# A change to a kernel

A Trainium2 kernel in raw Bass. Each change is traced through the code before it is run; then its result is given, and at the end why.

## The inputs

From the reference program:

~~~python
D_MODEL = 2048
BATCH = 1
SEQ = 256
DEPTH = 1
DEC_BATCH = 8
DEC_SEQ = 4
PAST_LEN = 2048
PAGE_SIZE = 128
MIX_A = D_MODEL // 2
MIX_B = D_MODEL - MIX_A
A_HEAD = 64
A_HEADS = MIX_A // A_HEAD
A_DECAY_RANK = 64
A_ICL_RANK = 64
A_GATE_RANK = 128
A_GN_EPS = A_HEAD * 1e-5
B_HEADS = 4
B_DV = MIX_B // B_HEADS
B_DQK = B_DV // 2
B_CONV = 4
B_CHUNK = 64
PEER_HEADS = 8
PEER_NKEYS = 128
PEER_NEXP = PEER_NKEYS * PEER_NKEYS
PEER_DKEY = 256
PEER_TOPK = 16
PEER_BLOCK = 128
NORM_EPS = 1e-6
A_SHIFT_COLS = 3 * MIX_A + A_DECAY_RANK + A_ICL_RANK + A_GATE_RANK
B_QK_COLS = 2 * B_HEADS * B_DQK
B_REST_COLS = 2 * MIX_B + 2 * B_HEADS
N_IN = A_SHIFT_COLS + B_QK_COLS + B_REST_COLS
A_SPLITS = (MIX_A, 2 * MIX_A, 3 * MIX_A, 3 * MIX_A + A_DECAY_RANK, 3 * MIX_A + A_DECAY_RANK + A_ICL_RANK)
B_SPLITS = (MIX_B, 2 * MIX_B, 2 * MIX_B + B_HEADS)
kernel_name = 'hybrid_rwkv7_mlstm_peer_step'
~~~

The reference program's inputs, by name, type and shape:

~~~text
x_prompt: float32 [1, 256, 2048]
x_sample: float32 [8, 4, 2048]
c_prompt: float32 [1, 2048]
c_sample: float32 [8, 2048]
state_rwkv_shift: float32 [1, 8, 3328]
state_rwkv_wkv: float32 [1, 8, 16, 64, 64]
state_mlstm_conv: float32 [1, 8, 3, 1024]
state_mlstm_C: float32 [1, 8, 4, 128, 256]
state_mlstm_n: float32 [1, 8, 4, 128]
state_mlstm_m: float32 [1, 8, 4]
w_ada: float32 [1, 2048, 12288]
b_ada: float32 [1, 12288]
norm_mix_g: float32 [1, 2048]
w_in: float32 [1, 2048, 6408]
a_mu: float32 [1, 3328]
a_w0: float32 [1, 1024]
a_w2: float32 [1, 64, 1024]
a_a0: float32 [1, 1024]
a_a2: float32 [1, 64, 1024]
a_g2: float32 [1, 128, 1024]
a_kk: float32 [1, 1024]
a_ka: float32 [1, 1024]
a_rk: float32 [1, 16, 64]
a_lnw: float32 [1, 1024]
a_lnb: float32 [1, 1024]
b_conv_w: float32 [1, 4, 1024]
b_conv_b: float32 [1, 1024]
b_ig_bias: float32 [1, 4]
b_fg_bias: float32 [1, 4]
b_norm_g: float32 [1, 1024]
w_out: float32 [1, 2048, 2048]
norm_ffn_g: float32 [1, 2048]
peer_wq: float32 [1, 2048, 2048]
peer_keys: float32 [1, 2, 8, 128, 128]
peer_u: float32 [1, 16384, 2048]
peer_v: float32 [1, 16384, 2048]
w_ada_final: float32 [2048, 4096]
b_ada_final: float32 [4096]
norm_final_g: float32 [2048]
~~~

## The kernel

This version passes the check below. Parts that the changes do not touch are left out, as marked.

~~~python
import math
from contextlib import ExitStack
import numpy as np
import concourse.bass as bass
from concourse import mybir
F32 = mybir.dt.float32
F32R = mybir.dt.float32r
U32 = mybir.dt.uint32
ALU = mybir.AluOpType
ACT = mybir.ActivationFunctionType
AX = mybir.AxisListType
P = 128
D = 2048
KT = D // P
TP, NB, TS = 256, 8, 4
SM = NB * TS
N = TP + SM
NS = NB + 1
MIX = D // 2
MT = MIX // P
AH, AHD = 16, 64
SHIFT = 3 * MIX + 256
AT = SHIFT // P
BH, DQK, DV = 4, 128, 256
CONV = 4
L = 64
# ... lines 27 to 29 left out
PH, NK, TOPK = 8, 128, 16
NEG = -3.0e38
def columns(sizes):
    at, out = 0, {}
# ... lines 34 to 38 left out
LEVELS = 6
# ... lines 40 to 46 left out
ARENA = 53208
RING_SLOTS = 4
M_CST0 = 0
M_MODS = M_CST0 + CST0_N
# ... lines 51 to 54 left out
M_SILC = M_CST1 + (CST1_N + 7) // 8 * 8
AUX, AUX_N = columns([("n0", NB * BH), ("m0", NB), ("conv", MT * NB * 3), ("shift", AT * NB), ("wg", KT * 36),
                      ("w2", MIX), ("a2", MIX), ("g2", MIX)])
M_AUX = M_SILC + KT * 32
M_ADAS = M_AUX + (AUX_N + 7) // 8 * 8
M_YMIX = M_ADAS + D
M_H = M_YMIX + KT * N
M_Q = M_H + KT * N
QUARTER = NK // 4
# ... lines 64 to 66 left out
M_ACTS = M_H2HI + KT * N
M_VACT = M_ACTS + 2 * QUARTER * N
M_PICKT = M_VACT + 8 * N
M_X1 = 45200
M_HOT = M_X1 + KT * N
# ... lines 72 to 75 left out
M_SMALL = M_HOT
# ... lines 77 to 84 left out
        at, n = cols[name]
# ... lines 86 to 115 left out
    at, n = CST1["sel"]
# ... lines 117 to 133 left out
    def link(self, ins):
        self.n = self.n + 1
        ins.then_inc(self.sem, 1)
        self.eng.wait_ge(self.sem, self.n)
def build(nc, T):
    ctx = ExitStack()
    with ctx:
        kept = ctx.enter_context(nc.sbuf_tensor("kept", [P, M_BASE], F32))
        staged = ctx.enter_context(nc.sbuf_tensor("staged", [P, ARENA - M_BASE], F32))
        ps = [ctx.enter_context(nc.psum_tensor(f"bank{i}", [P, 512], F32)) for i in range(8)]
        sems = {}
        def S(name):
            if name not in sems:
                sems[name] = ctx.enter_context(nc.semaphore(name))
            return sems[name]
        def words(at, *dims, rows=P, first=0):
            mem, at = (kept, at) if at < M_BASE else (staged, at - M_BASE)
            v = mem[first:first + rows, at:at + math.prod(dims)]
            if len(dims) > 1:
                names = "abcd"[:len(dims)]
                v = v.rearrange(f"p ({' '.join(names)}) -> p {' '.join(names)}", **dict(zip(names[1:], dims[1:])))
            return v
# ... lines 156 to 164 left out
        def over(v, axis, n):
            v = v.unsqueeze(axis)
            return v.broadcast_to([n if i == axis else d for i, d in enumerate(v.shape)])
        ident, ones, iota = cst0("ident"), cst0("ones"), cst0("iota")
        blk = cst1("blk")
        mods = words(M_MODS, 8, KT, NS)
        SH_A, SC_A, G_A, SH_C, SC_C, G_C, SH_F, SC_F = range(8)
# ... lines 172 to 227 left out
        za = ARENA - (2 * MT + 2) * N
# ... lines 229 to 234 left out
        b0 = M_Q + 2 * MT * N
# ... lines 236 to 246 left out
        HW = AH * AHD
        G = words(m1, AH, 5, L)
        m2 = m1 + 5 * AH * L
# ... lines 250 to 272 left out
        assert s0 + 1024 <= m2
        vm, SAm = words(m2, 4, NB, AHD), words(m2 + 2 * HW, 4, NB, AHD)
        G_s = words(M_AUX + AUX["a2"][0], 2, 2, 2, 2 * SM)
        Ti_s, Tt_s, X_s, mk_s = (words(M_AUX + AUX["a2"][0] + 4 * HS + e * HS, 4, SM) for e in range(4))
        SA_s = words(M_AUX + AUX["w2"][0], 4, AHD)
        Yt = words(M_AUX + AUX["w2"][0] + 256, 2, 2, AHD)
        h2 = words(M_H2, KT, N)
# ... lines 280 to 297 stand in the diff
        sc = words(m4, 3, GR, NK)
        rest = words(m4 + 3 * GR * NK, GR, NK)
        eq = words(m4 + 3 * GR * NK, PH * TOPK, TOPK)
        assert 4 * GR * NK <= QUARTER * N
        top = words(M_SMALL, GR, TOPK)
        topi = words(M_SMALL + 256, GR, TOPK)
        topf = words(M_SMALL + 512, GR, TOPK)
        posi = words(M_SMALL + 768, PH, TOPK)
        part = words(M_SMALL + 256, 2, PH, TOPK)
        partf = words(M_SMALL, 2, PH, TOPK)
        psum8 = words(M_SMALL + 896, 3, 2, PH)
# ... lines 309 to 323 left out
        base = nc.lookup_mloc(kept).addr
        assert nc.lookup_mloc(staged).addr == base + 4 * M_BASE
        def parts(name, at, *dims):
            t = nc.alloc_sbuf_tensor_at(name, [P, math.prod(dims)], F32R, offset=base + 4 * at)[:, :]
            if len(dims) > 1:
                names = "abcd"[:len(dims)]
                t = t.rearrange(f"p ({' '.join(names)}) -> p {' '.join(names)}", **dict(zip(names[1:], dims[1:])))
            return t
        ring_lo = parts("ring_lo", M_RING, RING_SLOTS, D)
        hi_front = [parts("hi_front0", q5, D), parts("hi_front1", M_ADAS, D)]
        hi_peer = parts("hi_peer", M_HI2, 2, D)
        h_hi, h_lo = parts("h_hi", q5 + D, KT, N), parts("h_lo", M_H, KT, N)
        assert q5 + D + KT * N <= za
        early = [words(q5 + D + KT * N + b * D, D) for b in range(2)]
        assert (q5 + D + KT * N) % 8 == 0 and q5 + D + KT * N + 2 * D <= za + MT * N
# ... lines 339 to 346 stand in the diff
            names = " ".join("xyz"[:len(v.shape) - 2])
            return v[..., TP:N].rearrange(f"p {names} (b t) -> p {names} b t", t=TS)
        ADA_TILES, Z_TILES = KT, 2 * AT - 2
        n_ada0 = 0
        n_z = n_ada0 + 2 * ADA_TILES
        n_ada1 = n_z + 50
        n_wo = n_ada1 + 4 * ADA_TILES
        n_q = n_wo + KT
        n_p = n_q + KT
        SEG = QUARTER
        segments = [("u", 0), ("u", 1), ("v", 0), ("u", 2), ("v", 1), ("u", 3), ("v", 2), ("v", 3)]
        n_end = n_p + len(segments) * SEG
        landed = [S(f"slot{i}_landed") for i in range(RING_SLOTS)]
        used = S("weights_used")
        def arrived(eng, n, i=0):
            eng.wait_ge(landed[n % RING_SLOTS], (i + (n // RING_SLOTS + 1)) * 16)
        def dense_index(n):
            return n - n_z if n < n_ada1 else n - n_wo + 50
        def acts_split_n(n):
            s = (n - n_p) // SEG
            return SEG * sum(what == "v" for what, _ in segments[:s]) + (n - n_p) % SEG
        def hi_slot(n):
            return hi_front[n % 2] if n < n_ada1 else hi_out[n % 2] if n < n_q else hi_peer[:, n % 2]
# ... lines 370 to 389 stand in the diff
        SPREAD_BANKS, GATE_BANKS, OUT_BANKS = (2, 3), (0, 1), (2, 3)
        STATE_BANKS = ((0, 1, 4, 5), (4, 5, 6, 7))
        x1_sum = ps[4]
        def y_at(kt):
            return (kt + MT) % KT
        def head_rows(f, n=8):
            return slice(64 + 32 * (f // 4), 64 + 32 * (f // 4) + n)
        PART = [slice(64 * e, 64 * e + 64) for e in range(2)]
        QUAD = [slice(32 * e, 32 * e + 32) for e in range(4)]
# ... lines 399 to 402 left out
        def t_sums(it, level, q, e):
            last = level == LEVELS - 1
# ... lines 405 to 426 left out
        def _(sp):
            def load(n, src, i=0, wait=True):
                if wait:
                    sp.wait_ge(used, i * RING_SLOTS + (n - RING_SLOTS + 1))
                sp.dma_start(ring[n % RING_SLOTS], src).then_inc(landed[n % RING_SLOTS], 16)
            def ada(j):
                part = ada_order[j]
                w, at = (T["w_ada"], part * D) if part < 6 else (T["w_adaf"], (part - 6) * D)
                for b in range(4):
                    for q in range(4):
                        n = ada_tile(j, b) + q
                        src = w[q * 512:(q + 1) * 512, at + b * 512:at + (b + 1) * 512]
                        if n >= RING_SLOTS:
                            sp.wait_ge(used, n - RING_SLOTS + 1)
                        sp.dma_start(ring[n % RING_SLOTS].rearrange("p (k c) -> p k c", k=4),
                                     src.rearrange("(k p) c -> p k c", p=P)).then_inc(landed[n % RING_SLOTS], 16)
            def tiles(n, src, count, at=0):
                with sp.Fori(0, count // RING_SLOTS) as i:
                    for j in range(RING_SLOTS):
                        load(n + j, src[bass.ds(i * RING_SLOTS + (at + j), 1)].rearrange("o p c -> (o p) c"), i)
            def load_gates(q, i, slot):
                sp.wait_ge(S("gates_applied"), i * 2 + (8 * (q - 1) + slot + 1))
                at = bass.ds(i * (2 * CHUNK * QUARTER) + slot * CHUNK * QUARTER, CHUNK * QUARTER)
                sp.dma_start(gates_in[slot], gates_dram[q - 1][:, at]).then_inc(S(f"gates_in{slot}"), 16)
# ... lines 451 to 453 left out
            def load_early(q, body, i=0):
                at = G_A * D + body * 512
                cols = slice(at, at + 512) if isinstance(i, int) else bass.ds(i * 512 + at, 512)
                if q >= 2 or body or not isinstance(i, int):
                    sp.wait_ge(S("early_used"), i * 4 + (4 * body + q - 1))
# ... lines 459 to 487 left out
            def load_out(j, i):
                load(n_wo + j, T["w_out"][bass.ds(i * RING_SLOTS + j, 1)].rearrange("o p c -> (o p) c"), i)
            with sp.Fori(0, 1) as i:
                for j in range(RING_SLOTS):
                    load_out(j, i)
            sp.wait_ge(S("wkv_sum"), 2)
            sp.dma_start(x1[:, 0:X_FRONT], T["x"][:, 0:X_FRONT]).then_inc(S("x_front"), 16)
# ... lines 495 to 505 stand in the diff
                if s == 3:
                    for slot in range(2):
                        sp.wait_ge(S(f"gates_stored{slot}"), 16 * (2 * GATE_BODIES + 1))
                if what == "u" and q < 2:
                    tiles(n0, T["peer_u"], SEG, q * QUARTER)
                elif what == "u":
                    with sp.Fori(0, SEG // 8) as i:
                        for j in range(8):
                            load(n0 + j, T["peer_u"][bass.ds(i * 8 + (q * QUARTER + j), 1)].rearrange("o p c -> (o p) c"),
# ... lines 515 to 517 left out
                else:
                    for half in range(2):
                        with sp.Fori(0, SEG // 16) as i:
                            for j in range(8):
# ... lines 522 to 524 left out
                                sp.wait_ge(used, i * 8 + (n - RING_SLOTS + 1))
                                sp.dma_start(ring[n % RING_SLOTS].rearrange("p (b d) -> p b d", b=2),
                                             src.rearrange("b a d -> a b d")).then_inc(landed[n % RING_SLOTS], 16)
                                if s == 6 and j % 4 == 3:
                                    load_gates(3, half * 2 + i, j // 4)
            sp.wait_ge(S("y_done"), 1)
            for b in range(4):
                sp.wait_ge(S("y_done_act"), sum(kt < 4 * b + 4 for kt in YN_ACT))
                sp.wait_ge(S("y_done_pool"), sum(kt < 4 * b + 4 for kt in YN_POOL))
                sp.dma_start(T["y"][:, 4 * b:4 * b + 4], yn[:, 4 * b:4 * b + 4]).then_inc(S("y_stored"), 16)
            sp.wait_ge(S("y_stored"), 64)
        @block.gpsimd
        def _(pool):
            for name, count in (("z_free", 2), ("zq_free", 2), ("zx_free", 2), ("out_free", 2), ("q_free", 2),
                                ("hot_done", 3), ("gelu_done", 4), ("gates_copied", 3), ("gates_stored0", 16),
                                ("gates_stored1", 16), ("g_mul", 3), ("x1_squared", 1), ("gates_applied", 2)):
                pool.sem_inc(S(name), count)
# ... lines 542 to 545 left out
            def lo(n, i=0):
                for at, c in enumerate(half_order(n)):
                    cols = slice(c * D // 2, (c + 1) * D // 2)
                    pool.wait_ge(S("hi_ready"), i * 8 + (2 * dense_index(n) + at + 1))
                    pool.tensor_tensor(ring_lo[:, n % RING_SLOTS, cols], ring[n % RING_SLOTS][:, cols],
                                       hi_slot(n)[:, cols].bitcast(F32), ALU.subtract).then_inc(S("lo_ready"), 1)
            def lo_tiles(n, count):
                with pool.Fori(0, count // RING_SLOTS) as i:
                    for j in range(RING_SLOTS):
                        lo(n + j, i)
# ... lines 556 to 558 left out
            pool.wait_ge(used, n_z + 50)
# ... lines 560 to 600 left out
            pool.wait_ge(S("masked_ready"), MASKS + 2)
            pool.wait_ge(S("tok_done"), GRAMS + 2)
            pool.tensor_tensor(vm, over(vtok_s2, 2, NB), over(over(cst1("seq"), 1, 4), 3, AHD), ALU.mult).then_inc(S("vm_ready"), 1)
            pool.wait_ge(S("rk_taken"), MT)
            pool.tensor_tensor(kf, kf, vf, ALU.mult).then_inc(S("bonus_ready"), 1)
            pool.wait_ge(S("state_step"), CH)
# ... lines 607 to 633 stand in the diff
            for at, kt in enumerate(LATE_SUMS):
                pool.wait_ge(S("squares"), 1 + KT + kt + 1)
                if at:
                    pool.wait_ge(S("late_sum"), at)
                pool.tensor_tensor(ysq[:, 0], ysq[:, 0], ysq[:, kt], ALU.add).then_inc(S("late_sum"), 1)
            pool.wait_ge(S("final_step"), 4)
            pool.tensor_tensor(yn[:, :, TP:N], yn[:, :, TP:N], over(xs3, 1, KT), ALU.mult).then_inc(S("final_step"), 1)
            pool.wait_ge(S("final_step"), 5)
            pool.tensor_tensor(samp(yn), samp(yn), over(mods[:, SH_F, :, 1:], 3, TS), ALU.add).then_inc(S("y_done"), 1)
            for kt in YN_POOL:
                pool.wait_ge(S("xn_ready"), KT + kt + 1)
# ... lines 645 to 647 left out
        def _(pe):
            def matmul(out, lhsT, rhs, start=True, stop=True):
                return pe.matmul(out, lhsT, rhs, start=start, stop=stop)
            def turn(out, in_):
                return pe.transpose(out, in_, ident[0:in_.shape[0], 0:in_.shape[0]])
            def norm_sum(sq, first, bank, parts, step=0):
                for kt in range(parts):
                    if kt == 0 or step:
                        pe.wait_ge(S("squares"), first + kt * step)
                    mm = matmul(ps[bank][:, 0:N], ones, sq[:, kt, :], kt == 0, kt == parts - 1)
                mm.then_inc(S("square_sum"), 1)
# ... lines 659 to 665 left out
            def ada_step(j, quarter, q):
# ... lines 667 to 679 left out
                mm.then_inc(used, 1)
# ... lines 681 to 695 left out
                mm.then_inc(S("early_used"), 1)
            def early_turn(i):
                pe.wait_ge(S("ada_copied"), i + 9)
                matmul(ps[7][:, bass.ds(i * (4 * NS), 4 * NS)], early_row, cst1("fold")).then_inc(S("ada_turned"), 1)
            def ada_more(count):
# ... lines 701 to 719 stand in the diff
                    elif split and kt % SPLITS[split][0] == 0:
                        pe.wait_ge(S("act_split"), SPLIT_BASE[split] + SPLITS[split][1] * (kt // SPLITS[split][0] + 1))
# ... lines 722 to 728 stand in the diff
                w = P if b < 2 else SM
                for q in range(3):
                    mm = turn(ps[4 + b][:, q * P:q * P + w], pick[0:w, b, q, :])
                mm.then_inc(S("picks_turned"), 1)
            pe.wait_ge(S("inputs_ready"), 1)
# ... lines 734 to 743 left out
            def gate_part(b):
                pe.wait_ge(S("act_split"), SPLIT_BASE["h"] + 5 * (b + 1))
# ... lines 746 to 822 left out
            def update(h, u, bank):
                pe.wait_ge(S("upd_used"), h * NS + (u - 3 if u >= 4 else 0))
                matmul(ps[bank][:, 0:DV], kwm[QUAD[u % 4], u // 4, :], vtok_s[QUAD[u % 4], h, 0:DV]).then_inc(S("upd_ready"), 1)
# ... lines 826 to 1139 left out
            def gate(i):
                f = HEAD_ORDER[i]
                if i >= 2:
                    pe.wait_ge(S("act_split"), SPLIT_BASE["y"] + 1 + i - 1)
                matmul(ps[GATE_BANKS[i % 2]][:, 0:N], aux("g2")[:, f * P:(f + 1) * P], low[:, 1, :]).then_inc(S("gate_sum"), 1)
            def spread(i):
# ... lines 1146 to 1148 left out
                matmul(ps[SPREAD_BANKS[i % 2]][:, 0:N], cst1("sel")[head_rows(f), (f % 4) * P:(f % 4 + 1) * P],
                       words(M_AUX, N, rows=8, first=head_rows(f).start)).then_inc(S("head_spread"), 1)
# ... lines 1151 to 1158 left out
                    gate(i)
                if 1 <= i <= 4:
                    new_states(1, 1, i - 1)
            pe.wait_ge(S("spread_used"), MT - 1)
            with pe.Fori(0, KT // 4) as i:
# ... lines 1164 to 1178 stand in the diff
                w = P if b < 2 else SM
                if b == 2:
                    pe.wait_ge(S("score_copied"), 1)
                for g in range(GR):
                    key = (g % 2) * PH + g // 2
                    mm = matmul(ps[4 * (b % 2) + g // 4][0:w, (g % 4) * NK:(g % 4 + 1) * NK], qT[:, g, b * P:b * P + w],
                                keys[:, key, :])
# ... lines 1186 to 1220 left out
            def v_tile(n, i, first, last, taken, gelus=None):
# ... lines 1222 to 1228 left out
                for dt, e in turns:
# ... lines 1230 to 1235 left out
                    cols = slice((e * 8 + dt) * P, (e * 8 + dt + 1) * P)
# ... lines 1237 to 1241 left out
                mm.then_inc(used, 1)
            def v_segment(s, q):
                n0 = n_p + s * SEG
                for half in range(2):
                    n = n0 + half * SEG // 2
                    before = 16 * q + 8 * half - 8
                    for j in range(4):
                        v_tile(n + j, 0, j == 0, False, before if before >= 0 else None,
                               min(q + 2, 4) * SEG if j == half == 0 and s < 7 else None)
                    with pe.Fori(1, 3) as i:
                        for j in range(4):
# ... lines 1253 to 1258 stand in the diff
                else:
                    pe.wait_ge(S("gates_copied"), 12 * GATE_BODIES + 3)
                    v_segment(s, q)
            pe.wait_ge(S("out_taken"), 57)
            pe.wait_ge(S("squares"), 1 + KT + KT - 1)
            matmul(ps[0][:, 0:N], ones, ysq[:, KT - 2, :], True, False)
            pe.wait_ge(S("late_sum"), len(LATE_SUMS))
            matmul(ps[0][:, 0:N], ones, ysq[:, 0, :], False, False)
            pe.wait_ge(S("squares"), 1 + KT + KT)
            matmul(ps[0][:, 0:N], ones, ysq[:, KT - 1, :], False, True).then_inc(S("square_sum"), 1)
        @block.scalar
        def _(act):
            chain = Chain(act, S("act_step"))
            eps = prm("eps", 0)
            def activate(out, in_, func, **kw):
                return act.activation(out, in_, func, **kw)
            def copy(out, in_):
                return act.activation(out, in_, ACT.Copy)
            def root(out, in_, scale, bias):
                return act.activation(out, in_, ACT.Sqrt, bias=bias, scale=scale)
            def norm_root(roots, c, bank):
                act.wait_ge(S("square_sum"), c)
                root(roots[:, 0, :], ps[bank][:, 0:N], 1.0 / D, eps).then_inc(S("norm_root"), 1)
            def ada_take(j, quarter):
                act.wait_ge(used, ada_tile(j, quarter) + 4)
                copy(adas[:, quarter * P:(quarter + 1) * P], ada_bank(j, quarter)[:, 0:P]).then_inc(S("ada_copied"), 1)
# ... lines 1285 to 1298 left out
            def early_take(i, first):
                act.wait_ge(S("early_used"), i * 4 + 4 * (first + 1))
                act.wait_ge(S("ada_turned"), i + (first + 5))
                copy(early_row, ps[6][:, 0:P]).then_inc(S("ada_copied"), 1)
            def hi(n, i=0):
                act.wait_ge(landed[n % RING_SLOTS], (i + (n // RING_SLOTS + 1)) * 16)
                if n >= n_z + 2:
                    act.wait_ge(used, i * 4 + (n - 1))
                for c in half_order(n):
                    cols = slice(c * D // 2, (c + 1) * D // 2)
                    copy(hi_slot(n)[:, cols], ring[n % RING_SLOTS][:, cols]).then_inc(S("hi_ready"), 1)
# ... lines 1310 to 1321 left out
            activate(csig, craw, ACT.Sigmoid).then_inc(S("cond_sig"), 1)
# ... lines 1323 to 1325 left out
            ins.then_inc(S("squares"), 1)
# ... lines 1327 to 1330 left out
            copy(wg_hi, aux("wg", KT, 36)).then_inc(S("act_hi"), 1)
            for b in range(4):
# ... lines 1333 to 1337 left out
                kts = slice(4 * b, 4 * b + 4)
# ... lines 1339 to 1341 left out
                act.wait_ge(S("inputs_ready"), 1 + 2 * b + 1)
                for kt in range(4 * b, 4 * b + 4):
                    activate(h_hi[:, kt, 0:TP], hT[:, kt, 0:TP], ACT.Identity, bias=mods[:, SH_A, kt, 0:1]
                             ).then_inc(S("act_hi"), 1)
                act.wait_ge(S("inputs_ready"), 1 + 2 * b + 2)
                copy(h_hi[:, kts, TP:N], hT[:, kts, TP:N]).then_inc(S("act_hi"), 1)
# ... lines 1348 to 1350 left out
            act.wait_ge(S("inputs_ready"), 11)
            with act.Fori(0, 2) as i:
                for j in range(4):
                    if j == 3:
                        early_take(i, 0)
                    act.wait_ge(used, i * 4 + (n_z + j + 1))
# ... lines 1357 to 1359 left out
                    copy(zqs[:, j % 2, :, 3:7], ps[j % 2][:, TP:N].rearrange("p (b t) -> p b t", t=TS)).then_inc(S("z_free"), 1)
                    copy(zqs[:, j % 2, :, 0:3],
                         conv0[:, bass.ds(i * 4 + j, 1)].rearrange("p o b t -> p (o b) t")).then_inc(S("zq_full"), 1)
                    act.wait_ge(S("conv_ready"), i * 4 + (j + 1))
                    activate(conv[:, 1, 0:TP + 56], conv[:, 0, 0:TP + 56], ACT.Sigmoid).then_inc(S("sig_ready"), 1)
# ... lines 1365 to 1436 left out
            for f in range(MT):
                for q, dst, bias in ((0, sig, "w0"), (1, B, "a0")):
                    act.wait_ge(S("low_sum"), 2 * f + q + 1)
                    activate(dst[:, f, :], ps[2 * q + f % 2][:, 0:N], ACT.Sigmoid, bias=prm(bias, f)).then_inc(S("low_used"), 1)
            act.wait_ge(S("head_sum"), 1)
            root(headed, ps[4][64:128, 0:N], 1.0, prm("zero", 0, rows=64, first=64)).then_inc(S("head_root"), 1)
# ... lines 1443 to 1450 left out
            activate(ar[:, :, 0, :], sig, ACT.Exp, scale=rate).then_inc(S("decays_ready"), 1)
            activate(ar[:, :, 1, :], lg, ACT.Exp, scale=rate).then_inc(S("decays_ready"), 1)
            act.wait_ge(S("k_new"), 1)
            activate(kd, lg, ACT.Exp, scale=-rate).then_inc(S("decays_ready"), 1)
# ... lines 1455 to 1458 left out
            for p in range(PAIRS):
                for u, dst in enumerate((vtok2, ktok2, G, AV)):
                    for half in range(2):
# ... lines 1462 to 1465 left out
                        copy(out, ps[4 + half][:, :].rearrange("p (h x) -> p h x", h=8)).then_inc(S("tok_done"), 1)
# ... lines 1467 to 1476 left out
                for i in range(1, LEVELS):
                    for q in range(2):
                        act.wait_ge(S("x_sum"), x_sums(p, i, q))
                        copy(X[:, 8 * q:8 * q + 8].rearrange("p h t -> p (h t)"), ps[q][:, :]).then_inc(S("x_copied"), 1)
                    if p == 1 and i >= 2:
                        for e in range(2):
                            f = 2 * (i - 2) + e
                            act.wait_ge(S("rk_sum"), f + 1)
                            copy(k[:, f, :], ps[4 + e][:, 0:N]).then_inc(S("rk_taken"), 1)
                    ada_more(1)
                    ada_more(1)
                for g in range(2):
                    act.wait_ge(S("pu_ready"), 4 * p + g + 1)
                    copy(PU[:, 4 * g:4 * g + 4].rearrange("p h e x -> p (h e x)"), ps[g][:, :]).then_inc(S("pu_act"), 1)
# ... lines 1491 to 1504 left out
            copy(ktok_s2.rearrange("p h x -> p (h x)"), ps[1][:, 0:256]).then_inc(S("tok_done"), 1)
            act.wait_ge(S("x_sum"), X_SUMS + 2)
            copy(X_s.rearrange("p h t -> p (h t)"), ps[0][:, 0:4 * SM]).then_inc(S("x_copied"), 1)
# ... lines 1508 to 1513 left out
            copy(SA_s.rearrange("p h i -> p (h i)"), ps[1][:, 0:256]).then_inc(S("sample_copied"), 1)
# ... lines 1515 to 1522 left out
            copy(y_hi[:, 0:MT], ymix[:, MT:KT]).then_inc(S("act_hi"), 1)
# ... lines 1524 to 1529 left out
            for f in range(MT):
                act.wait_ge(S("centred"), f + 1)
                activate(ysq_mix[:, f, :], ymix[:, f, :], ACT.Square).then_inc(S("ysq_ready"), 1)
            act.wait_ge(S("head_sum"), 2)
            root(headed, ps[2][64:128, 0:N], 1.0 / AHD, prm("gneps", 0, rows=64, first=64)).then_inc(S("head_root"), 1)
            hi(n_wo)
            act.wait_ge(S("wkv_stored"), 16)
            hi(n_wo + 1)
            for i, f in enumerate(HEAD_ORDER):
                act.wait_ge(S("gated"), i + 1)
# ... lines 1540 to 1574 stand in the diff
                for q in range(4):
                    ins = copy(sc[0:w, b, 4 * q:4 * q + 4].rearrange("p g k -> p (g k)"), ps[4 * (b % 2) + q][0:w, :])
                ins.then_inc(S("score_copied"), 1)
            for s, (what, q) in enumerate(segments):
                n0 = n_p + s * SEG
                def tile(i, j, ahead=True):
                    act.wait_ge(used, i * 4 + (n0 + j + 1))
                    if ahead:
                        hi(n0 + j + 2, i)
# ... lines 1584 to 1586 left out
                def y_square(kt):
                    act.wait_ge(S("out_taken"), 48 + kt + 1)
                    activate(ysq[:, kt, :], xo[:, kt, :], ACT.Square).then_inc(S("squares"), 1)
# ... lines 1590 to 1610 left out
                elif s == 0:
# ... lines 1612 to 1615 left out
                    activate(best, best, ACT.Exp).then_inc(S("exp_done"), 1)
# ... lines 1617 to 1639 left out
            for kt in YN_ACT:
                act.wait_ge(S("xn_ready"), KT + kt + 1)
# ... lines 1642 to 1644 left out
        def _(dve):
            chain = Chain(dve, S("dve_step"))
            link = chain.link
            tt = dve.tensor_tensor
            stt = dve.scalar_tensor_tensor
            def ts(out, in_, s1, s2, op0, op1=None):
                if op1 is None:
                    return dve.tensor_scalar(out, in_, s1, None, op0)
                return dve.tensor_scalar(out, in_, s1, s2, op0, op1)
# ... lines 1654 to 1658 left out
            tt(silc[:, :, 0:NS], craw, csig, ALU.mult).then_inc(S("inputs_ready"), 1)
            dve.wait_ge(S("norm_root"), 1)
            link(dve.reciprocal(rms[:, 1, :], rms[:, 0, :]))
            dve.wait_ge(S("act_hi"), 1)
            tt(wg_lo, aux("wg", KT, 36), wg_hi.bitcast(F32), ALU.subtract).then_inc(S("act_split"), 1)
# ... lines 1664 to 1672 left out
            for b in range(4):
                kts = slice(4 * b, 4 * b + 4)
                m = mods[:, SH_A, kts]
                dve.wait_ge(S("mods_raw"), 2 + b)
                tt(m, m, over(prm("bada", SH_A * KT + 4 * b, 4), 2, NS), ALU.add).then_inc(S("inputs_ready"), 1)
                dve.wait_ge(S("inputs_ready"), 1 + 2 * b + 1)
                tt(hs[:, kts], hs[:, kts], over(mods[:, SH_A, kts, 1:], 3, TS), ALU.add).then_inc(S("inputs_ready"), 1)
                for kt in range(4 * b, 4 * b + 4):
                    dve.wait_ge(S("act_hi"), HI_BASE["h"] + 5 * b + kt % 4 + 1)
# ... lines 1682 to 1690 left out
            for is_k in range(2):
                scale = 1.0 if is_k == 0 else DQK ** -0.5
# ... lines 1693 to 1744 left out
            for first, count, dst in ((0, 2, r), (8, 4, words(za, 2 * MT, N))):
                base = chain.n
# ... lines 1747 to 1958 left out
            dve.wait_ge(S("act_hi"), HI_BASE["y"] + 1)
            tt(y_lo[:, MT:KT], ymix[:, MT:KT], y_hi[:, 0:MT].bitcast(F32), ALU.subtract).then_inc(S("act_split"), 1)
# ... lines 1961 to 1978 left out
            def low_part(i):
                f = HEAD_ORDER[i]
                dve.wait_ge(S("act_hi"), HI_BASE["y"] + 1 + i + 1)
                tt(y_lo[:, f], ps[GATE_BANKS[i % 2]][:, 0:N], y_hi[:, y_at(f)].bitcast(F32), ALU.subtract
                   ).then_inc(S("act_split"), 1)
# ... lines 1984 to 2001 left out
            def gated_add(src, dst, gate, gate_s):
                own = src[:, TP:N].rearrange("p (b t) -> p b t", t=TS)
                link(tt(own, own, over(gate_s, 2, TS), ALU.mult))
                stt(out=dst[:, 0:TP], in0=src[:, 0:TP], scalar=gate, in1=dst[:, 0:TP], op0=ALU.mult, op1=ALU.add)
                return tt(dst[:, TP:N], src[:, TP:N], dst[:, TP:N], ALU.add)
            dve.wait_ge(S("mods_raw"), parts_stored(7))
            add_bias(2, 6)
            dve.wait_ge(S("x_front"), 16)
            sums = x1sq[:, 0]
# ... lines 2011 to 2059 stand in the diff
                R = slice(0, w)
                dve.wait_ge(S("score_copied"), b + 1)
                cand = sc[:, b].rearrange("p g k -> p (g k)").rearrange("p (h k) -> p h k", h=PH)
                rest2 = rest.rearrange("p g k -> p (g k)").rearrange("p (h k) -> p h k", h=PH)
                def best16(src, rest, out, index, groups):
# ... lines 2065 to 2067 left out
                    for g in range(groups):
                        dve.max_index(index[R, g, 0:8], out[R, g, 0:8], src[R, g])
# ... lines 2070 to 2112 left out
            def hot_rows(i, j, e):
# ... lines 2114 to 2116 left out
                    def at(row):
                        return pickT[:, row, bass.ds(token + t, 1)]
                    ts(hot1[:, e, t, :], ps[7][:, 0:NK], at(0), at(2), ALU.is_equal, ALU.mult)
                i2 = pickT[:, 1, bass.ds(token, HOT_TOKENS)]
                tt(hot2[:, e], over(ps[7][:, 0:NK], 1, HOT_TOKENS), over(i2, 2, NK), ALU.is_equal).then_inc(S("hot_ready"), 1)
# ... lines 2122 to 2132 left out
            def apply_gates(q, i, slot):
                dve.wait_ge(S(f"gates_in{slot}"), i * 16 + 16 * (4 * (q - 1) + 1))
                a = acts[q % 2][:, :, bass.ds(i * (2 * CHUNK) + slot * CHUNK, CHUNK)]
                tt(a, a, gates_in[slot].rearrange("p (t k) -> p k t", k=QUARTER), ALU.mult).then_inc(S("gates_applied"), 1)
            def split_acts(n, q, at, i=0):
                dve.wait_ge(used, i * 4 + (n - 1))
                a = acts[q % 2][:, bass.ds(i * 8 + at, 2), :]
                dve.tensor_copy(act_hi[:, n % 2], a).then_inc(S("acts_hi"), 1)
                dve.wait_ge(S("acts_hi"), i * 4 + (acts_split_n(n) + 1))
                tt(act_lo[:, n % 2], a, act_hi[:, n % 2].bitcast(F32), ALU.subtract).then_inc(S("acts_split"), 1)
            def v_acts(s, q):
# ... lines 2144 to 2146 left out
                for half in range(2):
# ... lines 2148 to 2155 left out
                    elif s == 7 and half == 1:
                        for j in range(1, 16):
                            split_acts(n1 + j, q, 2 * j)
                            if j == 9:
                                dve.wait_ge(S("squares"), 1 + KT + 8)
# ... lines 2161 to 2164 left out
                        dve.sem_inc(S("final_step"), 1)
# ... lines 2166 to 2230 left out
def kernel(x_prompt, x_sample, c_prompt, c_sample, state_rwkv_shift, state_rwkv_wkv, state_mlstm_conv,
# ... lines 2232 to 2242 left out
        at, n = PRM[name]
# ... lines 2244 to 2249 left out
    at = PRM["gatebias"][0]
# ... lines 2251 to 2259 left out
    w2, a2 = np.zeros((P, MIX), f), np.zeros((P, MIX), f)
# ... lines 2261 to 2280 left out
    arrays, T = {}, {}
    for name, a in ins.items():
        arrays[f"in_{name}"] = np.ascontiguousarray(a)
        T[name] = nc.dram_tensor(f"in_{name}", a.shape, F32, kind="ExternalInput").ap()
    for name, shape in OUTS.items():
        T[name] = nc.dram_tensor(f"out_{name}", shape, F32, kind="ExternalOutput").ap()
# ... lines 2287 to 2300 left out
~~~

## The check

Each version is built for the chip and then run in the instruction-level simulator with its race detector on. The run must end, and the outputs must be finite and agree with the reference within bounds. A version can fail by a data race, a semaphore race, a deadlock, NaN or inf, wrong values, a read of memory that it has not written, or a refusal by the build. The simulator fills memory that was never written with NaN and refuses most reads of bytes that still belong to an earlier tile.

## Change 1, to the kernel above

~~~diff
--- before.py
+++ after.py
@@ -280,18 +280,22 @@
         x1 = words(M_X1, KT, N)
         X_FRONT = 4
         assert M_X1 + X_FRONT * N <= m3
-        keys = words(30520, KT, NK)
+        AW = N + NS + 1
+        A_HI = M_H + 4 * HW
+        keys = words(M_SMALL + 1200, KT, NK)
         qT = words(M_ACTS, KT, N)
-        assert M_ACTS + KT * N <= 30520 and 30520 + KT * NK <= M_ACTS + QUARTER * N
+        assert M_ACTS + KT * N <= A_HI and M_SMALL + 1200 + KT * NK <= ARENA
         m4 = M_ACTS + QUARTER * N
-        x1sq = words(m4, KT, N)
-        rms2 = words(m4 + KT * N, 2, N)
+        x1sq = words(m2, 3, N)
+        rms2 = words(m2 + 3 * N, 2, N)
+        sample_rows = words(m2 + 5 * N, 2, 4, SM)
+        shift_q = words(m2 + 5 * N + 8 * SM, 2, NS)
+        assert m2 + 5 * N + 8 * SM + 2 * NS <= M_X1
         gain2_at = m4 + KT * N + 2 * N
         gain2 = words(m4 + KT * N + 2 * N, KT, NS)
         xt_s = words(m4 + KT * N + 2 * N + KT * NS, SM)
         ysq_mix = words(b0, MT, N)
-        m_hi_out = (b0 + MT * N + 7) // 8 * 8
-        assert m4 + 3 * N <= m_hi_out and m_hi_out + D <= gain2_at
+        assert A_HI + 2 * KT * AW <= gain2_at
         m_yhi = (m4 + KT * N + 2 * N + KT * NS + SM + 7) // 8 * 8
         assert m_yhi + KT * N <= m2
         GR = 2 * PH
@@ -339,8 +343,9 @@
         wg_at = za + MT * N
         wg_hi, wg_lo = parts("wg_hi", wg_at, KT, 36), parts("wg_lo", wg_at + KT * 36, KT, 36)
         y_hi, y_lo = parts("y_hi", m_yhi, KT, N), parts("y_lo", M_YMIX, KT, N)
-        hi_out = [parts("hi_out0", m_hi_out, D), parts("hi_out1", 30520 - D, D)]
-        assert m_yhi + KT * N <= m2 and M_ACTS + KT * N <= 30520 - D
+        hi_out = [parts("hi_out0", za + MT * N, D), parts("hi_out1", M_AUX + AUX["w2"][0], D)]
+        assert m_yhi + KT * N <= m2 and za + MT * N + D <= ARENA and D <= 2 * MIX
+        a_hi, a_lo = parts("a_hi", A_HI, KT, AW), parts("a_lo", A_HI + KT * AW, KT, AW)
         h2_hi, h2_lo = parts("h2_hi", M_H2HI, KT, N), parts("h2_lo", M_H2, KT, N)
         act_hi, act_lo = parts("act_hi", M_VACT, 2, 2, N), parts("act_lo", M_VACT + 4 * N, 2, 2, N)
         def samp(v):
@@ -370,20 +375,18 @@
         def half_order(n):
             return (1, 0) if n_wo <= n < n_q else (0, 1)
         SPLITS = {"h": (4, 5), "y": (8, 1)}
-        HI_BASE = {"h": 1, "y": 21, "h2": 30}
-        SPLIT_BASE = {"h": 1, "y": 21, "h2": 30}
+        HI_BASE = {"h": 1, "y": 21, "a": 30, "h2": 51}
+        SPLIT_BASE = {"h": 1, "y": 21, "a": 30, "h2": 51}
         YN_POOL = [3, 6, 9, 12, 14]
         YN_ACT = [kt for kt in range(KT) if kt not in YN_POOL]
         LATE_SUMS = range(8, KT - 2)
-        H2_POOL = list(range(3, KT, 2))
-        H2_DVE = [kt for kt in range(KT) if kt not in H2_POOL]
-        XN_ORDER = [0, 1, 3, 2] + [kt for b in range(5, KT, 2) for kt in (b, b - 1)]
-        HI_ORDER = [0, 1, 2, 4] + [kt for b in range(3, KT - 3, 2) for kt in (b, b + 3)] + [13, 15]
-        def xn_made(kt):
-            return XN_ORDER.index(kt) + 1
-        def h2_high(kt):
-            at = HI_ORDER.index(kt)
-            return HI_BASE["h2"] + at + 1 + (at >= 2)
+        def a_count(kt):
+            return 1 + 5 * (kt // 4) + kt % 4 + 1
+        def a_sample_count(b):
+            return 1 + 5 * (b + 1)
+        H2_SAMPLES_AT = 4
+        def h2_count(kt):
+            return kt + 1 + (kt >= H2_SAMPLES_AT)
         HEAD_ORDER = (0, 4, 1, 5, 2, 6, 3, 7)
         def head_bank(f):
             return 2 * (f // 4) + f % 2
@@ -495,11 +498,13 @@
             sp.wait_ge(S("gated"), MT)
             sp.wait_ge(S("wkv_new"), MT)
             sp.dma_start(x1[:, X_FRONT:KT], T["x"][:, X_FRONT:KT]).then_inc(S("x_back"), 16)
-            sp.dma_start(keys, T["keys"]).then_inc(S("keys_in"), 16)
             with sp.Fori(1, KT // RING_SLOTS) as i:
                 for j in range(RING_SLOTS):
                     load_out(j, i)
-            tiles(n_q, T["w_q"], KT)
+            tiles(n_q, T["w_q"], RING_SLOTS)
+            sp.wait_ge(used, n_q)
+            sp.dma_start(keys, T["keys"]).then_inc(S("keys_in"), 16)
+            tiles(n_q + RING_SLOTS, T["w_q"], KT - RING_SLOTS, RING_SLOTS)
             v_dram = T["peer_v"].rearrange("(a b) d -> b a d", b=NK)
             for s, (what, q) in enumerate(segments):
                 n0 = n_p + s * SEG
@@ -607,27 +612,13 @@
             pool.dma_start(T["wkv_p"], state).then_inc(S("wkv_stored"), 16)
             for j in range(2):
                 lo(n_wo + j)
-            def pool_low(kt):
-                pool.wait_ge(S("act_hi"), h2_high(kt))
-                pool.tensor_tensor(h2_lo[:, kt, 0:TP], h2[:, kt, 0:TP], h2_hi[:, kt, 0:TP].bitcast(F32),
-                                   ALU.subtract).then_inc(S("pool_split"), 1)
             for j in range(2, RING_SLOTS):
                 lo(n_wo + j)
             pool.wait_ge(S("wkv_new"), MT)
             pool.dma_start(T["wkv_s"], wkv_s).then_inc(S("wkv_stored"), 16)
             lo_tiles(n_wo + RING_SLOTS, KT - RING_SLOTS)
             pool.wait_ge(S("wkv_stored"), 32)
-            lo(n_q)
-            for kt in H2_POOL:
-                h2_kt = h2[:, kt, 0:TP]
-                pool.wait_ge(S("xn_ready"), xn_made(kt))
-                pool.tensor_scalar(h2_kt, h2_kt, mods[:, SH_C, kt, 0:1], None, ALU.add).then_inc(S("pool_shift"), 1)
-                if kt > H2_POOL[0]:
-                    pool_low(kt - 2)
-            pool_low(H2_POOL[-1])
-            for j in range(1, RING_SLOTS):
-                lo(n_q + j)
-            lo_tiles(n_q + RING_SLOTS, n_end - n_q - RING_SLOTS)
+            lo_tiles(n_q, n_end - n_q)
             for slot in range(2):
                 pool.wait_ge(S(f"c_stored{slot}"), 32)
             pool.wait_ge(S("final_step"), 1)
@@ -701,19 +692,25 @@
                 ada_places.append(count)
                 for _ in range(min(count, len(pending))):
                     ada_step(*pending.pop(0))
+            def x1_norm_sum():
+                pe.wait_ge(S("squares"), 1 + KT)
+                matmul(x1_sum[:, 0:N], ones, x1sq[:, 0, :], True, False)
+                pe.wait_ge(S("x1_squared"), KT + 1)
+                matmul(x1_sum[:, 0:N], ones, x1sq[:, 1 + (KT - 1) % 2, :], False, True).then_inc(S("square_sum"), 1)
             def dense(n, hi, lo, i, bank, split=None, middle=None):
                 w_hi, w_lo = hi_slot(n), ring_lo[:, n % RING_SLOTS]
                 rows = [*range(MT, KT), *range(MT)] if split == "y" else [*range(KT)]
                 for kt in range(KT):
                     ka = rows[kt]
-                    if kt == 8 and middle is not None:
+                    if kt == 8 and middle == "norm":
+                        x1_norm_sum()
+                    elif kt == 8 and middle is not None:
                         early_step(i, middle)
                     if kt % 8 == 0:
                         pe.wait_ge(S("lo_ready"), i * 8 + (2 * dense_index(n) + kt // 8 + 1))
-                    if split == "h2":
+                    if split == "a":
                         if kt % 4 == 0:
-                            pe.wait_ge(S("act_split"), SPLIT_BASE["h2"] + 1 + sum(t < kt + 4 for t in H2_DVE))
-                            pe.wait_ge(S("pool_split"), sum(t < kt + 4 for t in H2_POOL))
+                            pe.wait_ge(S("act_split"), SPLIT_BASE["a"] + a_sample_count(kt // 4))
                     elif split == "y":
                         if kt % 8 == 0:
                             pe.wait_ge(S("act_split"), SPLIT_BASE["y"] + (1 if kt == 0 else 1 + MT))
@@ -722,7 +719,7 @@
                     cols = slice(ka * P, (ka + 1) * P)
                     kh = y_at(ka) if split == "y" else ka
                     for e, (w, a, at) in enumerate(((w_hi, hi, kh), (w_hi, lo, ka), (w_lo, hi, kh))):
-                        mm = matmul(ps[bank][:, 0:N], w[:, cols], a[:, at, :], kt == 0 and e == 0,
+                        mm = matmul(ps[bank][:, 0:a.shape[2]], w[:, cols], a[:, at, :], kt == 0 and e == 0,
                                     kt == KT - 1 and e == 2)
                 mm.then_inc(used, 1)
             def turn_picks(b):
@@ -1164,15 +1161,13 @@
                 for j in range(4):
                     pe.wait_ge(S("out_free"), i * 4 + (j + 1))
                     dense(n_wo + j, y_hi, y_lo, i, OUT_BANKS[j % 2], "y")
-            pe.wait_ge(S("squares"), 1 + KT)
-            matmul(x1_sum[:, 0:N], ones, x1sq[:, 0, :], True, False)
-            pe.wait_ge(S("x1_squared"), KT + 1)
-            matmul(x1_sum[:, 0:N], ones, x1sq[:, 1 + (KT - 1) % 2, :], False, True).then_inc(S("square_sum"), 1)
-            pe.wait_ge(S("out_free"), KT + 2)
-            with pe.Fori(0, KT // 4) as i:
+            for j in range(4):
+                pe.wait_ge(S("q_free"), j + 1)
+                dense(n_q + j, a_hi, a_lo, 0, j % 2, "a", "norm" if j == 0 else None)
+            with pe.Fori(1, KT // 4) as i:
                 for j in range(4):
                     pe.wait_ge(S("q_free"), i * 4 + (j + 1))
-                    dense(n_q + j, h2_hi, h2_lo, i, j % 2, "h2")
+                    dense(n_q + j, a_hi, a_lo, i, j % 2, "a")
             pe.wait_ge(S("q_free"), KT + 2)
             pe.wait_ge(S("keys_in"), 16)
             for b in range(3):
@@ -1253,6 +1248,7 @@
                             v_tile(n + j, i, False, False, None)
                     for j in range(4):
                         v_tile(n + j, 3, False, j == 3, None)
+            pe.wait_ge(S("act_split"), SPLIT_BASE["h2"] + KT + 1)
             for s, (what, q) in enumerate(segments):
                 if what == "u":
                     u_segment(s, q)
@@ -1540,35 +1536,30 @@
                 if i == 5:
                     act.wait_ge(S("wkv_sum"), 2)
                 copy(y_hi[:, y_at(f)], ps[GATE_BANKS[i % 2]][:, 0:N]).then_inc(S("act_hi"), 1)
-            def square_out(i, j, m):
-                act.wait_ge(used, i * 4 + (n_wo + m + 1))
-                hi(n_wo + m + 2, i)
-                act.wait_ge(S("out_free"), i * 4 + (m + 3))
-                activate(x1sq[:, 1 + j % 2, :], x1[:, bass.ds(i * 4 + m, 1)].rearrange("p o n -> p (o n)"), ACT.Square
-                         ).then_inc(S("x1_squared"), 1)
-            with act.Fori(0, KT // 4 - 1) as i:
-                for j in range(4):
-                    square_out(i, j, j)
-            with act.Fori(0, 1) as i:
-                for j in range(4):
-                    square_out(i, j, KT - 4 + j)
+            for m in range(KT):
+                act.wait_ge(used, n_wo + m + 1)
+                hi(n_wo + m + 2)
+                act.wait_ge(S("out_free"), m + 3)
+                activate(x1sq[:, 1 + m % 2, :], x1[:, m, :], ACT.Square).then_inc(S("x1_squared"), 1)
+                if m == 0:
+                    act.wait_ge(S("inputs_ready"), 12)
+                    copy(a_hi[:, :, N:N + NS], mods[:, SH_C])
+                    copy(a_hi[:, :, N + NS], mods[:, SH_C, :, 0]).then_inc(S("act_hi"), 1)
+                activate(a_hi[:, m, 0:TP], x1[:, m, 0:TP], ACT.Identity, scale=gain2[:, m, 0:1]).then_inc(S("act_hi"), 1)
+                if m % 4 == 3:
+                    b = m // 4
+                    act.wait_ge(S("inputs_ready"), 13 + b)
+                    copy(a_hi[:, 4 * b:4 * b + 4, TP:N], sample_rows[:, b % 2]).then_inc(S("act_hi"), 1)
             norm_root(rms2, 2, 4)
-            for at, kt in enumerate(HI_ORDER):
-                if at == 2:
-                    act.wait_ge(S("inputs_ready"), 12)
+            for m in range(KT):
+                act.wait_ge(used, n_q + m + 1)
+                hi(n_q + m + 2)
+                if m == H2_SAMPLES_AT:
+                    act.wait_ge(S("inputs_ready"), 17)
                     copy(h2_hi[:, :, TP:N], h2[:, :, TP:N]).then_inc(S("act_hi"), 1)
-                if kt in H2_POOL:
-                    act.wait_ge(S("pool_shift"), H2_POOL.index(kt) + 1)
-                    copy(h2_hi[:, kt, 0:TP], h2[:, kt, 0:TP]).then_inc(S("act_hi"), 1)
-                else:
-                    act.wait_ge(S("xn_ready"), xn_made(kt))
-                    activate(h2_hi[:, kt, 0:TP], h2[:, kt, 0:TP], ACT.Identity, bias=mods[:, SH_C, kt, 0:1]
-                             ).then_inc(S("act_hi"), 1)
-            with act.Fori(0, KT // 4) as i:
-                for j in range(4):
-                    act.wait_ge(used, i * 4 + (n_q + j + 1))
-                    hi(n_q + j + 2, i)
-                    copy(qT[:, bass.ds(i * 4 + j, 1)].rearrange("p o n -> p (o n)"), ps[j % 2][:, 0:N]).then_inc(S("q_free"), 1)
+                act.wait_ge(S("xn_ready"), m + 1)
+                activate(h2_hi[:, m, 0:TP], h2[:, m, 0:TP], ACT.Identity, bias=mods[:, SH_C, m, 0:1]
+                         ).then_inc(S("act_hi"), 1)
             for b in range(3):
                 w = P if b < 2 else SM
                 act.wait_ge(S("scores"), b + 1)
@@ -2011,49 +2002,73 @@
             dve.memset(x1sq[:, 2], 0.0)
             link(dve.memset(sums, 0.0))
             link(stt(out=gain2, in0=mods[:, SC_C], scalar=1.0, in1=over(prm("gffn"), 2, NS), op0=ALU.add, op1=ALU.mult))
-            base = chain.n
-            for first, last in ((0, X_FRONT // 4), (X_FRONT // 4, KT // 4)):
-                if first:
+            dve.sem_inc(S("inputs_ready"), 1)
+            def a_low(kt):
+                dve.wait_ge(S("act_hi"), HI_BASE["a"] + a_count(kt))
+                stt(out=a_lo[:, kt, 0:TP], in0=x1[:, kt, 0:TP], scalar=gain2[:, kt, 0:1],
+                    in1=a_hi[:, kt, 0:TP].bitcast(F32), op0=ALU.mult, op1=ALU.subtract).then_inc(S("act_split"), 1)
+            def a_low_samples(b):
+                kts = slice(4 * b, 4 * b + 4)
+                dve.wait_ge(S("act_hi"), HI_BASE["a"] + a_sample_count(b))
+                tt(a_lo[:, kts, TP:N], sample_rows[:, b % 2], a_hi[:, kts, TP:N].bitcast(F32), ALU.subtract
+                   ).then_inc(S("act_split"), 1)
+            for m in range(KT):
+                if m == X_FRONT:
                     dve.wait_ge(S("x_back"), 16)
-                with dve.Fori(first, last) as i:
-                    chain.n = i * 4 + base
-                    for j in range(4):
-                        dve.wait_ge(S("x1_squared"), i * 4 + (j + 1))
-                        dve.wait_ge(S("squares"), i * 4 + (j + 1))
-                        tt(sums, sums, x1sq[:, 1 + (j + 1) % 2], ALU.add).then_inc(S("squares"), 1)
-                        dve.wait_ge(used, i * 4 + (n_wo + j + 1))
-                        dve.wait_ge(S("out_free"), i * 4 + (j + 2))
-                        def at(a):
-                            return a[:, bass.ds(i * 4 + j, 1)].rearrange("p o n -> p (o n)")
-                        ga = at(mods[:, G_A])
-                        gated_add(ps[OUT_BANKS[j % 2]], at(x1), ga[:, 0:1], ga[:, 1:NS]).then_inc(S("out_free"), 1)
-            chain.n = base + KT
-            dve.wait_ge(S("out_free"), KT + 2)
+                dve.wait_ge(S("x1_squared"), m + 1)
+                dve.wait_ge(S("squares"), m + 1)
+                tt(sums, sums, x1sq[:, 1 + (m + 1) % 2], ALU.add).then_inc(S("squares"), 1)
+                dve.wait_ge(used, n_wo + m + 1)
+                dve.wait_ge(S("out_free"), m + 2)
+                gated_add(ps[OUT_BANKS[m % 2]], x1[:, m, :], mods[:, G_A, m, 0:1], mods[:, G_A, m, 1:NS]
+                          ).then_inc(S("out_free"), 1)
+                if m == 1:
+                    dve.wait_ge(S("act_hi"), HI_BASE["a"] + 1)
+                    tt(a_lo[:, :, N:N + NS], mods[:, SH_C], a_hi[:, :, N:N + NS].bitcast(F32), ALU.subtract)
+                    tt(a_lo[:, :, N + NS], mods[:, SH_C, :, 0], a_hi[:, :, N + NS].bitcast(F32), ALU.subtract
+                       ).then_inc(S("act_split"), 1)
+                if m % 4 == 3:
+                    b = m // 4
+                    dve.wait_ge(S("out_free"), m + 3)
+                    tt(sample_rows[:, b % 2].rearrange("p k (b t) -> p k b t", t=TS), samp(x1[:, 4 * b:4 * b + 4]),
+                       over(gain2[:, 4 * b:4 * b + 4, 1:], 3, TS), ALU.mult).then_inc(S("inputs_ready"), 1)
+                if m:
+                    a_low(m - 1)
+                    if m % 4 == 0:
+                        a_low_samples(m // 4 - 1)
+            a_low(KT - 1)
+            a_low_samples(KT // 4 - 1)
             h2s = samp(h2)
-            link(tt(h2s, samp(x1), over(gain2[:, :, 1:], 3, TS), ALU.mult))
             dve.wait_ge(S("norm_root"), 2)
             link(dve.reciprocal(ps[3][:, 0:N], rms2[:, 0, :]))
+            link(dve.tensor_copy(rms2[:, 1, :], ps[3][:, 0:N]))
+            def q_out(m):
+                q, sh = ps[m % 2], shift_q[:, m % 2]
+                dve.wait_ge(used, n_q + m + 1)
+                dve.tensor_copy(sh, q[:, N:N + NS])
+                link(tt(q[:, 0:N], q[:, 0:N], rms2[:, 1, :], ALU.mult))
+                ts(qT[:, m, 0:TP], q[:, 0:TP], sh[:, 0:1], None, ALU.add)
+                tt(qT[:, m, TP:N].rearrange("p (b t) -> p b t", t=TS), q[:, TP:N].rearrange("p (b t) -> p b t", t=TS),
+                   over(sh[:, 1:], 2, TS), ALU.add).then_inc(S("q_free"), 1)
             def h2_low(kt):
-                dve.wait_ge(S("act_hi"), h2_high(kt))
+                dve.wait_ge(S("act_hi"), HI_BASE["h2"] + h2_count(kt))
                 stt(out=h2_lo[:, kt, 0:TP], in0=h2[:, kt, 0:TP], scalar=mods[:, SH_C, kt, 0:1],
                     in1=h2_hi[:, kt, 0:TP].bitcast(F32), op0=ALU.add, op1=ALU.subtract).then_inc(S("act_split"), 1)
-            def h2_row(kt):
-                stt(out=h2[:, kt, 0:TP], in0=x1[:, kt, 0:TP], scalar=gain2[:, kt, 0:1], in1=ps[3][:, 0:TP],
+            for m in range(KT):
+                q_out(m)
+                stt(out=h2[:, m, 0:TP], in0=x1[:, m, 0:TP], scalar=gain2[:, m, 0:1], in1=ps[3][:, 0:TP],
                     op0=ALU.mult, op1=ALU.mult).then_inc(S("xn_ready"), 1)
-            lows = list(H2_DVE)
-            for at, kt in enumerate(XN_ORDER):
-                h2_row(kt)
-                if at == 1:
+                if m == 2:
+                    link(tt(h2s, samp(x1), over(gain2[:, :, 1:], 3, TS), ALU.mult))
                     link(tt(h2[:, :, TP:N], h2[:, :, TP:N], over(ps[3][:, TP:N], 1, KT), ALU.mult))
                     tt(h2s, h2s, over(mods[:, SH_C, :, 1:], 3, TS), ALU.add).then_inc(S("inputs_ready"), 1)
-                if at % 2 and at > 1:
-                    h2_low(lows.pop(0))
-                if at == 5:
-                    dve.wait_ge(S("act_hi"), HI_BASE["h2"] + 3)
+                if m:
+                    h2_low(m - 1)
+                if m == H2_SAMPLES_AT + 1:
+                    dve.wait_ge(S("act_hi"), HI_BASE["h2"] + H2_SAMPLES_AT + 1)
                     tt(h2_lo[:, :, TP:N], h2[:, :, TP:N], h2_hi[:, :, TP:N].bitcast(F32), ALU.subtract
                        ).then_inc(S("act_split"), 1)
-            for kt in lows:
-                h2_low(kt)
+            h2_low(KT - 1)
             iota16 = iota[:, 0:TOPK]
             for b in range(3):
                 w = P if b < 2 else SM
~~~

### Trace

1. Hunks, in order.
   - Layout: `keys` moves to `M_SMALL + 1200`. `x1sq`, `rms2`, `sample_rows`, `shift_q` go to `m2`. `A_HI = M_H + 4 * HW`, `AW` = 288+9+1 = 298.
   - `hi_out` moves to `za + MT * N` and the aux `w2` columns; new `a_hi`, `a_lo`.
   - Bases: "a" = 30, "h2" = 51; new count helpers; pool lists and orders removed.
   - SP: the `keys` load moves behind `used >= n_q`, after the first four w_q loads.
   - Pool: `pool_low`, `pool_shift`, `pool_split` removed; plain `lo_tiles(n_q, ...)`.
   - PE: norm sum moves into tile `n_q` at kt 8; q matmuls read `a_hi`/`a_lo`, 298 columns, banks 0 and 1; new `act_split` wait before the segments.
   - ACT: unrolled squares, `a_hi` rows, then `h2_hi` rows without the qT copy.
   - DVE: unrolled sums, `a_low`, `q_out` finishing q from PSUM, `h2` rows afterwards, `ps[3]` holding the reciprocal.

2. Algebra. h2 = x1·gain2·r + shift, so W·h2 = r·(W·(x1·gain2)) + W·shift. Columns N..N+8 carry the shift vectors. `q_out` copies them to `sh`, scales by `rms2[:, 1, :]`, then adds `sh[:, 0:1]` or `sh[:, 1:]` over samples. Column 297 is filled from `mods[:, SH_C, :, 0]` in both halves and never used. The result matches, and 298 fp32 is 1192 bytes, inside a 2 KiB bank.

3. Arena sums. `za` = 53208 − 18·288 = 48024. `hi_out0` spans 50328..52376. `M_SMALL` = 45200 + 4608 = 49808, so `keys` spans 51008..53056, which is within 53208 and overlaps `hi_out0`. Does the keys DMA hit a live `hi_out0`? `sp.wait_ge(used, n_q)` means every w_out tile is consumed, and q tiles use `hi_peer`. That wait closes it. `hi_out1` covers `w2` and `a2` and stops before `g2`, which the gates still read. The last readers of `w2`/`a2`, of the `za` rows, and the value of `M_HI2` are in left-out lines, so nothing is claimed there.

4. `x1sq` at `m2` lies over `vm`, 2048 words: 864+576+256+18 = 1714 words. Can PE still read `vm` at the DVE memset? `new_states(1, 1, i - 1)` comes at i 1..4. DVE `low_part(7)` needs the ACT copy of gate 7, issued on PE after those, and the Trainium skill's tensor-engine page states that matmuls complete in program order. The printed order covers it.

5. `inputs_ready`: 11 before. `dve.sem_inc` gives 12, and it follows linked `gain2`, whose completion the DVE has waited for. Four sample products give 13..16; h2 samples give 17. ACT waits 12, `13 + b`, 17. The values agree.

6. `act_hi` for "a": pad 1, then 5 per block: 21 increments, 30+21 = 51. `a_count(0)` = 2, `a_count(15)` = 20, `a_sample_count(3)` = 21. `act_split` follows the same order: pad at m=1, `a_low(0)` at m=1, `a_low(3)` and samples 0 at m=4. PE at kt 0 waits 30+6, which is pad, four rows and samples. h2: rows 0..3 are 1..4, ACT samples 5, rows 4.. at `kt + 2`; DVE waits 51+5 at m=5 for samples. Total is 17, matching `SPLIT_BASE["h2"] + KT + 1`.

7. Deadlock by hand. At m=0, ACT waits `used` n_wo+1, then `out_free` 3 (seed 2 plus the first `gated_add`), squares, then `inputs_ready` 12, already given. At m=3, DVE adds, waits `out_free` 6, makes samples (13), then `a_low(2)` needs ACT row 2, which is done. ACT row 3 then needs 13. At m=4 DVE needs `x1_squared` 5: seed 1 plus ACT squares 0..3. At m=15 the tail drains likewise. PE at kt 8 of `n_q` needs `squares` 17 and `x1_squared` 17, neither depending on tile `n_q`. Then norm root, reciprocal, `used` n_q+1, `q_out(0)`. No cycle appears.

8. Reuse of `sample_rows`: b=2 writes slot 0 at m=11. ACT's read for b=0 was counted in `act_hi` and awaited by `a_low_samples(0)` at m=4. That is ordered.

9. qT against the pool DMA of `wkv_s`: pool waits `wkv_stored` 32 before `lo_tiles(n_q, ...)`. PE needs `lo_ready`, and DVE writes qT only after `used`. This chain survives the removed pool block.

10. `ps[3]`. `dve.reciprocal(ps[3][:, 0:N], ...)` writes it, and each row m reads it: `in1=ps[3][:, 0:TP]`. In the old code PE's q tiles waited for the splits of every h2 row, so all reads of `ps[3]` preceded the scores. What orders them now? PE runs `pe.wait_ge(S("q_free"), KT + 2)`, `keys_in`, then for b=0 writes `ps[4 * (b % 2) + g // 4]`; g = 12..15 gives `ps[3]`. `q_free` is seeded 2 and `q_out(m)` adds one, so 18 is reached by the last instruction of `q_out(15)`. In the loop body `q_out(m)` comes first and the stt reading `ps[3]` comes after it. Row 15's read therefore follows the increment that releases PE.

11. Is there another edge? The only PE wait inside the score loop is `if b == 2: score_copied`. `keys_in` comes from an SP wait on `used >= n_q`, long before. The new `act_split` wait at 68 stands before the segments, after the scores. ACT's `xn_ready` 16 wait orders ACT's score copy, not PE's matmul. So DVE's read of bank 3, partitions 0..127, for m=15 is unordered with PE's writes to bank 3. Twelve matmuls in banks 0..2 stand between in issue, which is elapsed time and not an ordering. The PSUM page also calls for semaphore guarding per bank and quadrant.

12. Remaining places. `sc` overlaps `gain2`: ACT copies scores after its own `xn_ready` 16 wait, so row 15's gain read is finished. `q_out` has one PSUM tensor input per instruction. Banks 0 and 1 return to PE only after `q_free`. These hold.

13. Weighing: counts, algebra and progress hold on the printed lines. The unseen layout leaves some doubt but shows no fault. The definite finding is the missing edge between the last h2 row's read of `ps[3]` and the first score block's write of `ps[3]`. The forecast is a data race reported on that bank.

Verdict before the run: it fails with a data race (chance of passing: 14 in 100).

### Result

The version failed with a data race.

~~~text
PsumBankConflict: PSUM bank conflict (core 0): PE WRITE(bank3) and the earlier DVE READ(bank3) both use PSUM bank 3, partitions 0-31, and nothing orders them: the earlier instruction is DVE instruction #754 and engine PE is only synchronized with DVE instructions through #753.
Prior Instruction I-18321 : DVE TensorScalarPtr out=[dt.float32@staged_set+8416:[[43168, 128], [1, 256]]] in=[dt.float32@staged_set+39480:[[43168, 128], [1, 256]], dt.float32@staged_set+27847:[[43168, 128], [1, 1]], dt.float32@bank3_set:[[512, 128], [1, 256]]] op0=AluOpType.mult reverse0=False op1=AluOpType.mult reverse1=False apply_transpose=False is_tensor_scalar_addr=False is_scalar_tensor_tensor=True is_tensor_tensor_scan=False negate_second_output=False  update:S[xn_ready]++1
Current Instruction I-7986 :  PE Matmult out=[dt.float32@bank3_set:[[512, 128], [1, 128]]] in=[dt.float32@staged_set+41736:[[43168, 128], [1, 128]], dt.float32@staged_set+16768:[[43168, 128], [1, 128]]] start_tensor_calc=True stop_tensor_calc=True tile_size=(128, 128) tile_position=(0, 0) 
~~~

## Trying a fix

Steps 10 and 11 found this fault: the DVE read with `update:S[xn_ready]++1` is instruction #754, row 15's read of `ps[3]`, and PE is synchronized only through #753, the end of `q_out(15)`. A repair must make PE wait for `xn_ready` at `KT`.

~~~diff
--- before.py
+++ after.py
@@ -1170,4 +1170,5 @@
                     dense(n_q + j, a_hi, a_lo, i, j % 2, "a")
             pe.wait_ge(S("q_free"), KT + 2)
+            pe.wait_ge(S("xn_ready"), KT)
             pe.wait_ge(S("keys_in"), 16)
             for b in range(3):
~~~

Each h2 row adds one to `xn_ready`, so 16 includes row 15's read of bank 3, and the first score matmul now starts after it. Row 15 needs `q_out(15)`, whose tile PE has already issued, so no cycle forms. The later `xn_ready` increments come from the final rows, after the scores. The remaining risk is a later conflict in left-out layout, hidden because this run stopped at the first score block. Chance of passing: 80 in 100.

The patched version passed the check.

The pass confirms that waiting for `xn_ready` 16 orders row 15's bank-3 read before every score matmul; the patched version was not run on a chip. The patch cures the fault. The sentence before the patch that a repair must make PE wait for `xn_ready` at `KT` is too strong: issuing row 15's `stt` ahead of the last instruction of `q_out(15)` would also put the read before `q_free` 18. The patch gives up the overlap that `q_free` 18 allowed between row 15's `stt` and the first twelve matmuls, in banks 0 to 2. That later `xn_ready` increments come from the final rows rests on left-out lines.

## Why change 1 failed

The Trainium skill's PSUM page gives the deciding rule: two engines on one bank × quadrant need an ordering. It measures an overlapping PE write and DVE read as `PSUM_COLLISION` with wrong read data, so a chip's result can be wrong if the two accesses overlap. Before the change, each row's split, on which the q tiles waited, followed that row's bank-3 read.

The trace in hindsight. The trace's forecast was right, and by the real cause; steps 10 and 11 decided it.

Step 7 is false at "ACT row 3 then needs 13": row 3's `activate` has no such wait, and only the sample copy after it waits for `inputs_ready` 13. The progress argument is unaffected.

Steps 4 and 9 rest partly on left-out lines (the `new_states` body and the placement of `wkv_s`), and step 3 left the aux and `za` readers open. The patched version keeps those layouts, so the check found no fault there.

To carry over. When work that releases a PSUM wait is moved ahead of another read in the same loop trip, check what still orders that read, the last trip's above all: some wait of the writing engine, on this semaphore or another, must cover the last read of every bank and quadrant it writes next, including banks the semaphore was not named for.
